# Slot tags for the residual rows of the output projection, and the points where the second norm and router of earlier row blocks run among the last output-projection chunks

A Trainium2 kernel in Tile, reviewed for correctness before it was run.

## The reference

~~~python
import math
import jax, jax.numpy as jnp
from jax import lax
import numpy as np
D_MODEL = 2048
BATCH = 1
SEQ = 1024
DEPTH = 1
GRID_W = 64
CTX_LEN = 256
N_MOD = 6
ATT_HEADS = 8
ATT_HEAD_DIM = 64
ATT_V_DIM = 2 * ATT_HEAD_DIM
QK_WIDTH = ATT_HEADS * 2 * ATT_HEAD_DIM
ATT_WIDTH = ATT_HEADS * ATT_V_DIM
Q_BLOCK = 128
ROPE_BASE = 10000.0
AXIS_ROT = ATT_HEAD_DIM // 2
POOL_WINDOWS = (2, 4, 8, 16)
POOL_GROUPS = len(POOL_WINDOWS)
POOL_WIDTH = D_MODEL // 4
POOL_GROUP_DIM = POOL_WIDTH // POOL_GROUPS
CONV_WIDTH = D_MODEL // 4
CONV_K = 3
MIX_WIDTH = ATT_WIDTH + POOL_WIDTH + CONV_WIDTH
IN_WIDTH = 2 * QK_WIDTH + ATT_WIDTH + POOL_WIDTH + 3 * CONV_WIDTH
SPLIT_POINTS = (QK_WIDTH, 2 * QK_WIDTH, 2 * QK_WIDTH + ATT_WIDTH,
                2 * QK_WIDTH + ATT_WIDTH + POOL_WIDTH,
                2 * QK_WIDTH + ATT_WIDTH + POOL_WIDTH + CONV_WIDTH,
                2 * QK_WIDTH + ATT_WIDTH + POOL_WIDTH + 2 * CONV_WIDTH)
N_EXPERTS = 16
EXPERT_FF = 1024
CAP_FACTOR = 2
EPS = 1e-6
kernel_name = 'hybrid_parallel_group_dit_block'
def rmsnorm(x, g):
    x32 = x.astype(jnp.float32)
    y = x32 * lax.rsqrt(jnp.mean(x32 * x32, axis=-1, keepdims=True) + EPS)
    return y.astype(x.dtype) * g
def modulate(h, shift, scale):
    return h * (1.0 + scale) + shift
def axial_rope_tables(row, col, dtype):
    inv = 1.0 / (ROPE_BASE ** (jnp.arange(0, AXIS_ROT, 2, dtype=jnp.float32) / AXIS_ROT))
    ang = jnp.concatenate([row[:, None].astype(jnp.float32) * inv,
                           col[:, None].astype(jnp.float32) * inv], axis=-1)
    return jnp.cos(ang).astype(dtype), jnp.sin(ang).astype(dtype)
def apply_rope(x, cos, sin):
    c = cos[None, :, None, None, :]
    s = sin[None, :, None, None, :]
    x1, x2 = x[..., :ATT_HEAD_DIM // 2], x[..., ATT_HEAD_DIM // 2:]
    return jnp.concatenate([x1 * c - x2 * s, x1 * s + x2 * c], axis=-1)
def split_groups(u):
    B, n, _ = u.shape
    q, k, v, p, gb, gc, xin = jnp.split(u, SPLIT_POINTS, axis=-1)
    q = q.reshape(B, n, ATT_HEADS, 2, ATT_HEAD_DIM)
    k = k.reshape(B, n, ATT_HEADS, 2, ATT_HEAD_DIM)
    v = v.reshape(B, n, ATT_HEADS, ATT_V_DIM)
    return q, k, v, p, gb, gc, xin
def diff_attn_core(q, k, v, lam):
    s = jnp.einsum('bqhmd,bkhmd->bhmqk', q, k).astype(jnp.float32) * (ATT_HEAD_DIM ** -0.5)
    a = jax.nn.softmax(s, axis=-1)
    w = (a[:, :, 0] - lam * a[:, :, 1]).astype(v.dtype)
    return jnp.einsum('bhqk,bkhe->bqhe', w, v)
def diff_attn_blocked(q, k, v, lam):
    B, n = q.shape[:2]
    nb = n // Q_BLOCK
    qb = q.reshape(B, nb, Q_BLOCK, ATT_HEADS, 2, ATT_HEAD_DIM).transpose(1, 0, 2, 3, 4, 5)
    o = lax.map(lambda qblk: diff_attn_core(qblk, k, v, lam), qb)
    return o.transpose(1, 0, 2, 3, 4).reshape(B, n, ATT_HEADS, ATT_V_DIM)
def pool_mix(p, pool_w, pool_scale):
    B, n, _ = p.shape
    p32 = p.astype(jnp.float32)
    cs = jnp.concatenate([jnp.zeros((B, 1, POOL_WIDTH), jnp.float32), jnp.cumsum(p32, axis=1)], axis=1)
    t = jnp.arange(n)
    feats = []
    for g, w in enumerate(POOL_WINDOWS):
        lo = jnp.clip(t - w // 2, 0, n)
        hi = jnp.clip(t + w - w // 2, 0, n)
        sl = slice(g * POOL_GROUP_DIM, (g + 1) * POOL_GROUP_DIM)
        cnt = (hi - lo).astype(jnp.float32)[None, :, None]
        feats.append((cs[:, hi, sl] - cs[:, lo, sl]) / cnt - p32[..., sl])
    f = jnp.stack(feats, axis=2).astype(p.dtype)
    y = jnp.einsum('bngc,gcd->bngd', f, pool_w).reshape(B, n, POOL_WIDTH)
    return y * pool_scale
def conv_mix(gb, gc, xin, conv_w):
    z = gc * xin
    zp = jnp.pad(z, ((0, 0), (1, 1), (0, 0)))
    y = zp[:, :-2] * conv_w[0] + zp[:, 1:-1] * conv_w[1] + zp[:, 2:] * conv_w[2]
    return gb * y
def mixer_output(att, p, gb, gc, xin, subln_g, lam_init, pool_w, pool_scale, conv_w, w_out):
    B, n = att.shape[:2]
    a = (rmsnorm(att, subln_g) * (1.0 - lam_init)).reshape(B, n, ATT_WIDTH)
    y = jnp.concatenate([a, pool_mix(p, pool_w, pool_scale), conv_mix(gb, gc, xin, conv_w)], axis=-1)
    return y @ w_out
def expert_choice_ffn(h, w_router, w_gate, w_up, w_down):
    B, n, D = h.shape
    cap = CAP_FACTOR * n // N_EXPERTS
    aff = jax.nn.softmax((h @ w_router).astype(jnp.float32), axis=-1)
    g, idx = lax.top_k(aff.transpose(0, 2, 1), cap)
    xg = jax.vmap(lambda hb, ib: hb[ib])(h, idx)
    a = jnp.einsum('becd,edf->becf', xg, w_gate)
    u = jnp.einsum('becd,edf->becf', xg, w_up)
    y = jnp.einsum('becf,efd->becd', jax.nn.silu(a) * u, w_down) * g[..., None].astype(h.dtype)
    return jax.vmap(lambda ib, yb: jnp.zeros((n, D), yb.dtype).at[ib.reshape(-1)].add(yb.reshape(-1, D)))(idx, y)
def setup_inputs(seed: int = 0) -> dict:
    key = jax.random.key(seed)
    ks = jax.random.split(key, 24)
    nrm = lambda k, s: jax.random.normal(k, s, jnp.float32)
    D, L = D_MODEL, DEPTH
    return {
        'x': nrm(ks[0], (BATCH, SEQ, D)),
        'c': nrm(ks[1], (BATCH, D)),
        'ctx': nrm(ks[2], (BATCH, CTX_LEN, D)),
        'c_ctx': nrm(ks[3], (D,)),
        'w_ada': nrm(ks[4], (L, D, N_MOD * D)) * (0.5 * D ** -0.5),
        'b_ada': nrm(ks[5], (L, N_MOD * D)) * 0.02,
        'norm1_g': 1.0 + 0.02 * nrm(ks[6], (L, D)),
        'norm2_g': 1.0 + 0.02 * nrm(ks[7], (L, D)),
        'w_in': nrm(ks[8], (L, D, IN_WIDTH)) * D ** -0.5,
        'w_out': nrm(ks[9], (L, MIX_WIDTH, D)) * MIX_WIDTH ** -0.5,
        'lambda_q1': 0.1 * nrm(ks[10], (L, ATT_HEAD_DIM)),
        'lambda_k1': 0.1 * nrm(ks[11], (L, ATT_HEAD_DIM)),
        'lambda_q2': 0.1 * nrm(ks[12], (L, ATT_HEAD_DIM)),
        'lambda_k2': 0.1 * nrm(ks[13], (L, ATT_HEAD_DIM)),
        'subln_g': 1.0 + 0.02 * nrm(ks[14], (L, ATT_V_DIM)),
        'pool_w': nrm(ks[15], (L, POOL_GROUPS, POOL_GROUP_DIM, POOL_GROUP_DIM)) * POOL_GROUP_DIM ** -0.5,
        'pool_scale': 1.0 + 0.1 * nrm(ks[16], (L, POOL_WIDTH)),
        'conv_w': nrm(ks[17], (L, CONV_K, CONV_WIDTH)) * CONV_K ** -0.5,
        'w_router': nrm(ks[18], (L, D, N_EXPERTS)) * D ** -0.5,
        'w_gate': nrm(ks[19], (L, N_EXPERTS, D, EXPERT_FF)) * D ** -0.5,
        'w_up': nrm(ks[20], (L, N_EXPERTS, D, EXPERT_FF)) * D ** -0.5,
        'w_down': nrm(ks[21], (L, N_EXPERTS, EXPERT_FF, D)) * EXPERT_FF ** -0.5,
        'final_g': 1.0 + 0.02 * nrm(ks[22], (D,)),
    }
def reference(x, c, ctx, c_ctx, w_ada, b_ada, norm1_g, norm2_g, w_in, w_out, lambda_q1, lambda_k1,
              lambda_q2, lambda_k2, subln_g, pool_w, pool_scale, conv_w, w_router, w_gate, w_up, w_down,
              final_g):
    B, n, D = x.shape
    rows = n // GRID_W
    row = jnp.repeat(jnp.arange(rows), GRID_W)
    col = jnp.tile(jnp.arange(GRID_W), rows)
    cos, sin = axial_rope_tables(row, col, x.dtype)
    sc = jax.nn.silu(c)
    scc = jax.nn.silu(c_ctx)
    xc = ctx
    for l in range(DEPTH):
        last = l == DEPTH - 1
        mod_x = (sc @ w_ada[l] + b_ada[l]).reshape(B, N_MOD, 1, D)
        mod_c = (scc @ w_ada[l] + b_ada[l]).reshape(N_MOD, D)
        lam_init = 0.8 - 0.6 * math.exp(-0.3 * l)
        lam = (jnp.exp(jnp.sum(lambda_q1[l] * lambda_k1[l]).astype(jnp.float32))
               - jnp.exp(jnp.sum(lambda_q2[l] * lambda_k2[l]).astype(jnp.float32)) + lam_init)
        hx = modulate(rmsnorm(x, norm1_g[l]), mod_x[:, 0], mod_x[:, 1])
        hc = modulate(rmsnorm(xc, norm1_g[l]), mod_c[0], mod_c[1])
        qx, kx, vx, px, bx, cx, ix = split_groups(hx @ w_in[l])
        qc, kc, vc, pc, bc, ccg, ic = split_groups(hc @ w_in[l])
        qx = apply_rope(qx, cos, sin)
        kx = apply_rope(kx, cos, sin)
        k_all = jnp.concatenate([kc, kx], axis=1)
        v_all = jnp.concatenate([vc, vx], axis=1)
        att_x = diff_attn_blocked(qx, k_all, v_all, lam)
        mix_x = mixer_output(att_x, px, bx, cx, ix, subln_g[l], lam_init, pool_w[l], pool_scale[l],
                             conv_w[l], w_out[l])
        x = x + mod_x[:, 2] * mix_x
        h2 = modulate(rmsnorm(x, norm2_g[l]), mod_x[:, 3], mod_x[:, 4])
        x = x + mod_x[:, 5] * expert_choice_ffn(h2, w_router[l], w_gate[l], w_up[l], w_down[l])
        if not last:
            att_c = diff_attn_core(qc, kc, vc, lam)
            mix_c = mixer_output(att_c, pc, bc, ccg, ic, subln_g[l], lam_init, pool_w[l], pool_scale[l],
                                 conv_w[l], w_out[l])
            xc = xc + mod_c[2] * mix_c
            h2c = modulate(rmsnorm(xc, norm2_g[l]), mod_c[3], mod_c[4])
            xc = xc + mod_c[5] * expert_choice_ffn(h2c, w_router[l], w_gate[l], w_up[l], w_down[l])
    return rmsnorm(x, final_g)
_drawn_inputs = setup_inputs
def setup_inputs(seed=0):
    import zlib
    import numpy as np
    out = dict(_drawn_inputs(seed))
    spreads = {}
    factors = {'norm1_g': 6.595,
     'norm2_g': 28.19,
     'lambda_q1': 200.0,
     'lambda_k1': 2.9,
     'lambda_q2': 47.152,
     'lambda_k2': 25.696,
     'subln_g': 174.259,
     'pool_scale': 22.465,
     'final_g': 22.914,
     'ctx': 2.851,
     'c_ctx': 4.211}
    for name, (base, spread) in spreads.items():
        noise = np.random.default_rng([zlib.crc32(name.encode()), seed]).standard_normal(out[name].shape)
        drawn = base * np.exp(spread * noise) if base else spread * noise
        out[name] = __import__('jax').numpy.asarray(drawn.astype(out[name].dtype))
    for name, factor in factors.items():
        out[name] = (out[name] * factor).astype(out[name].dtype)
    return out
~~~

## The kernel before

This version deadlocked:

~~~text
DeadlockException: Deadlock detected!
Tile x1r_19902 (needed by I-19903, InstDMACopy from kernel.py::760) is waiting for a slot of tag 'x1' of pool 'ln' (bufs=2); all of that tag's slots are held by x1_19580, x1_19582.
Tile es_t_21108 (needed by I-21109, InstTensorCopy from kernel.py::834) is waiting for a slot of tag 'es' of pool 'es' (bufs=3); all of that tag's slots are held by es_t_20927, es_t_20932, es_t_20937.
Tile er_t_21111 (needed by I-21112, InstDMACopy from kernel.py::827) is waiting for a slot of tag 'er' of pool 'er' (bufs=6); all of that tag's slots are held by er_t_20940, er_t_20942, er_t_20944, er_t_20946, er_t_20948, er_t_20950.
If the tiles on a line above must be live at the same time, raise bufs= for their tag or give some of them another tag.
  line 986, in kernel: with tile.TileContext(nc) as tc:
~~~

Parts that the change does not touch are left out, as marked.

~~~python
from contextlib import ExitStack
import numpy as np
import concourse.bass as bass
import concourse.tile as tile
from concourse import mybir
from concourse._compat import with_exitstack
F32 = mybir.dt.float32
F32R = mybir.dt.float32r
BF16 = mybir.dt.bfloat16
I32 = mybir.dt.int32
U32 = mybir.dt.uint32
AF = mybir.ActivationFunctionType
ALU = mybir.AluOpType
AX = mybir.AxisListType.X
PSUM = bass.MemoryType.PSUM
DRAM = bass.MemoryType.DRAM
P = 128
D = 2048
KT = D // P
SEQ = 1024
CTX = 256
NKEY = CTX + SEQ
NA = 768
QB = 256
NQB = SEQ // QB
HEADS = 8
NE = 16
CAP = 128
FF = 1024
NFT = FF // P
EPS = 1e-6
POOL_WINDOWS = (2, 4, 8, 16)
OFF_Q, OFF_K, OFF_V, OFF_P, OFF_GB, OFF_GC, OFF_X = 0, 1024, 2048, 3072, 3584, 4096, 4608
LAM_INIT = 0.2
# ... lines 35 to 64 left out
class Pools:
# ... lines 66 to 68 left out
    def __call__(self, name, bufs=1, side=None, space=None):
        kw = {}
        if side:
            kw["side"] = side
        if space is not None:
            kw["space"] = space
        if space is not DRAM:
            kw["reuse_waits"] = "tile"
        g = self.tc.tile_pool(name=name, bufs=bufs, **kw)
# ... lines 78 to 86 left out
def nosync(tc, later, earlier):
    if earlier is not None:
        tc.add_manual_dep(later.ins, earlier.ins.name,
                          mybir.DependencyInfo(mybir.DependencyClass.NoSync, mybir.DependencyReason.DATA),
                          reason="accumulation groups of one bank in order")
def block_kernel(tc, I, out, dbg=None):
    nc = tc.nc
    pe, act, dve, gp, sp = nc.tensor, nc.scalar, nc.vector, nc.gpsimd, nc.sync
    mk = Pools(tc)
    dbg = dbg or {}
    def mm(o, l, r, start=True, stop=True):
        return pe.matmul(o, l, r, start=start, stop=stop, skip_group_check=True)
    dr = mk("dram", space=DRAM)
    kS = [dr.tile([2, P, NKEY], F32R, name=f"kS{h}") for h in range(HEADS)]
    qS = [[dr.tile([2, P, QB], F32R, name=f"qS{h}_{b}") for b in range(NQB)] for h in range(HEADS)]
    vS = [dr.tile([2, P, NKEY // P, P], F32R, name=f"vS{h}") for h in range(HEADS)]
    pS = [dr.tile([P, SEQ], F32, name=f"pS{g}") for g in range(4)]
    gbS = [dr.tile([P, SEQ], F32, name=f"gbS{g}") for g in range(4)]
    zS = [dr.tile([P, SEQ], F32, name=f"zS{g}") for g in range(4)]
    mixS = [dr.tile([KT, P, QB], F32, name=f"mixS{b}") for b in range(NQB)]
    ssS = [dr.tile([HEADS, QB], F32, name=f"ssS{b}") for b in range(NQB)]
    sclS = [dr.tile([HEADS * 2, P], F32, name=f"sclS{b}") for b in range(NQB)]
    rowS = dr.tile([48, P], F32, name="rowS")
    acc = dr.tile([SEQ, D], F32, name="acc")
    h2S = dr.tile([SEQ, D], F32, name="h2S")
    cp = mk("const", side="left")
    cst = cp.tile([P, 163], F32, name="cst")
# ... lines 114 to 120 left out
    vecs = adump.tile([P, 512], F32, name="vecs", tag="dump")
# ... lines 122 to 132 left out
    colA = cp.tile([P, P], F32, name="colA")
    colB = cp.tile([P, 49], F32, name="colB")
# ... lines 135 to 140 left out
    st = cp.tile([P, KT, 32], F32, name="st")
    neglam = cp.tile([P, 1], F32, name="neglam")
    mods = cp.tile([P, 6, KT], F32, name="mods")
    modc = cp.tile([P, 2, KT], F32, name="modc")
    a_x = cp.tile([P, KT], F32, name="a_x")
    a_c = cp.tile([P, KT], F32, name="a_c")
    s0C = cp.tile([P, NQB, HEADS, 2], F32, name="s0C")
    lsm = cp.tile([P, 8], F32, name="lsm")
    def hc_tile(name):
        return hC.tile([P, 4, QB], F32R, name=name, tag="hc")
    ptr = mk("ptr", bufs=1, side="left", space=PSUM)
    def tr_bank(name, pool=None):
        return (pool or ptr).tile([P, 512], F32, name=name, tag="tr")
# ... lines 154 to 173 left out
    def ada_block(m, j):
        pm = pada.tile([P, 512], F32, name="ada_ps", tag="ada")
        for hb in range(2):
            c0 = m * D + j * 512 + hb * 256
            for u in range(4):
                wt = adap.tile([P, 4, 256], F32, name="ada_w", tag="ada_w")
# ... lines 180 to 183 left out
        sb = adap.tile([P, 512], F32, name="ada_s", tag="ada_s", bufs=1)
        act.copy(sb, pm)
        pc = pada.tile([P, 512], F32, name="ada_pc", tag="ada")
# ... lines 187 to 198 left out
    xcT = xn_pool.tile([P, KT, CTX], F32, name="xcT", tag="xcT", bufs=1)
    xT = [ring.tile([P, NA], F32, name=f"xT{k}") for k in range(KT)]
    rst = cp.tile([P, 24], F32, name="rst")
    ssq = cp.tile([P, 48], F32, name="ssq")
# ... lines 203 to 210 left out
    def norm_tile(pool, src, j, name):
        xt = pool.tile([P, D], F32, name=name, tag="xn")
        sp.dma_start(xt, src)
        dump = [adump.tile([P, D // 2], BF16, name="dump", tag="dump") for _ in range(2)]
# ... lines 215 to 217 left out
    for i in range(8):
        src = I["x"][0, i * P:(i + 1) * P] if i < 6 else I["ctx"][0, (i - 6) * P:(i - 5) * P]
        xt = norm_tile(xn_pool, src, i, "xt")
        for g in range(4):
            t = pga.tile([P, 512], F32, name="trx", tag="gx1")
# ... lines 223 to 225 left out
            if i < 6:
                for q in range(4):
                    k = 4 * g + q
                    eng = act.copy if q % 2 == 0 else dve.tensor_copy
                    eng(xT[k][:, i * P:(i + 1) * P], t[:, q * P:(q + 1) * P])
            else:
                eng = act.copy if g % 2 == 0 else dve.tensor_copy
                eng(xcT[:, 4 * g:4 * g + 4, (i - 6) * P:(i - 5) * P], t.rearrange("p (k n) -> p k n", n=P))
    hx = [None] * KT
    hc = [None] * 4
    def modulate(j):
        ch, cl = hc_tile(f"hch{j}"), hc_tile(f"hcl{j}")
        hc[j] = (ch, cl)
        for q in range(4):
            k = 4 * j + q
            hi = ring.tile([P, NA], F32R, name=f"hxh{k}")
            lo = ring.tile([P, NA], F32R, name=f"hxl{k}")
# ... lines 243 to 249 left out
    def w_unit(wap, k0, c0, pool, rbufs, sbufs, lo_eng):
        r = pool.tile([P, 8, P], F32, name="w_raw", tag="w_raw", bufs=rbufs)
        sp.dma_start(r, wap[k0 * P:(k0 + 8) * P, c0:c0 + P].rearrange("(k p) n -> p k n", p=P))
        s = pool.tile([P, 2, 8, P], F32R, name="w_split", tag="w_split", bufs=sbufs)
# ... lines 254 to 257 left out
    class ChunkA:
        def __init__(self, off, with_ctx):
            self.off, self.with_ctx = off, with_ctx
            self.x1 = pga.tile([P, 512], F32, name="g_x1", tag="gx1")
            self.x2 = pga.tile([P, 256], F32, name="g_x2", tag="gx2")
            self.c = pga.tile([P, 256], F32, name="g_c", tag="gc") if with_ctx else None
            self.u = {}
        def step(self, k):
# ... lines 266 to 269 left out
            ch, cl = hc[k // 4]
            fl = lambda first, last: dict(start=(k == 0 and first), stop=(k == KT - 1 and last))
            for wl, hh, hcx, first, last in ((0, hi, ch, True, False), (0, lo, cl, False, False), (1, hi, ch, False, True)):
                w = s[:, wl, k % 8, :]
                mm(self.x1, w, hh[:, 0:512], **fl(first, last))
                mm(self.x2, w, hh[:, 512:NA], **fl(first, last))
                if self.with_ctx:
# ... lines 277 to 287 left out
    cosA = ev.tile([P, NA], F32, name="cosA")
    sinA = ev.tile([P, NA], F32, name="sinA")
    sp.dma_start(cosA, I["rope"][0, :, 0:NA])
    sp.dma_start(sinA, I["rope"][1, :, 0:NA])
    def hl_store(src, n, dst_hi, dst_lo, scale, pool, bufs):
        hi = pool.tile([P, 512], F32R, name="e_hi", tag="e_hi", bufs=bufs)
        lo = pool.tile([P, 512], F32R, name="e_lo", tag="e_lo", bufs=bufs)
        act.activation(hi[:, :n], src, AF.Copy, scale=scale)
        if scale == 1.0:
            dve.tensor_tensor(lo[:, :n], src, raw(hi[:, :n]), op=ALU.subtract)
        else:
            dve.scalar_tensor_tensor(lo[:, :n], src, scale, raw(hi[:, :n]), op0=ALU.mult, op1=ALU.subtract)
        for o, i in ((dst_hi, hi), (dst_lo, lo)):
            for dst, a, b in o:
                sp.dma_start(raw(dst), raw(i[:, a:b]))
    def rope_piece(ps, n, cos, sin, dst_hi, dst_lo, scale, pool, bufs):
        r = pool.tile([P, 512], F32, name="e_raw", tag="e_raw", bufs=2)
        act.copy(r[:, :n], ps)
        sw = pool.tile([P, 512], F32, name="e_sw", tag="e_sw", bufs=bufs)
# ... lines 307 to 310 left out
        dve.tensor_tensor(r[:, :n], r[:, :n], sw[:, :n], op=ALU.add)
        hl_store(r[:, :n], n, dst_hi, dst_lo, scale, pool, bufs)
    def evac_k(h, ps, n, tok0, cos, sin, pool, bufs):
        d = [[(kS[h][hl, :, CTX + tok0:CTX + tok0 + n], 0, n)] for hl in range(2)]
        rope_piece(ps, n, cos, sin, d[0], d[1], 1.0, pool, bufs)
    def evac_q(h, ps, n, tok0, cos, sin, pool, bufs):
        d = [[(qS[h][(tok0 + a) // QB][hl], a, a + QB) for a in range(0, n, QB)]
             for hl in range(2)]
        rope_piece(ps, n, cos, sin, d[0], d[1], 0.125, pool, bufs)
    def evac_v(h, ps, n, key0, pool, bufs):
        r = pool.tile([P, 512], F32, name="e_raw", tag="e_raw", bufs=2)
# ... lines 322 to 326 left out
        d = [[(vS[h][hl, :, kt0:kt0 + n // P, :].rearrange("p k e -> p (k e)"), 0, n)] for hl in range(2)]
        hl_store(t[:, :n], n, d[0], d[1], 1.0, pool, bufs)
    def evac_plain(ps, n, dst, pool):
        r = pool.tile([P, 512], F32, name="e_raw", tag="e_raw", bufs=2)
        act.copy(r[:, :n], ps)
        sp.dma_start(dst, r[:, :n])
    def finish_k(c, h):
        evac_k(h, c.x1, 512, 0, cosA[:, 0:512], sinA[:, 0:512], ev, 1)
        evac_k(h, c.x2, 256, 512, cosA[:, 512:NA], sinA[:, 512:NA], ev, 1)
        d = [[(kS[h][hl, :, 0:CTX], 0, CTX)] for hl in range(2)]
        hl_store(c.c, CTX, d[0], d[1], 1.0, ev, 1)
    def finish_v(c, h):
        evac_v(h, c.c, CTX, 0, ev, 1)
        evac_v(h, c.x1, 512, CTX, ev, 1)
        evac_v(h, c.x2, 256, CTX + 512, ev, 1)
    def run_chunk(off, with_ctx):
# ... lines 343 to 360 left out
    def prep_b():
        for j in range(4):
            hb.append((hc_tile(f"hbh{j}"), hc_tile(f"hbl{j}")))
        for i in range(2):
            xt = xb_pool.tile([P, D], F32, name="xt_b", tag="xn")
            sp.dma_start(xt, I["x"][0, NA + i * P:NA + (i + 1) * P])
            dump = [xb_pool.tile([P, D // 2], BF16, name="dump_b", tag="dump") for _ in range(2)]
# ... lines 368 to 370 left out
            for j in range(4):
# ... lines 372 to 376 left out
                for q in range(4):
# ... lines 378 to 380 left out
                    sc = xb_pool.tile([P, P], F32, name="xb_t", tag="xb_t", bufs=2)
                    dve.tensor_scalar(sc, tq, a_x[:, k:k + 1], mods[:, 0, k:k + 1], op0=ALU.mult, op1=ALU.add)
                    dve.tensor_tensor(lo[:, q, cs], sc, raw(hi[:, q, cs]), op=ALU.subtract)
    for h in range(HEADS):
        c = run_chunk(OFF_Q + h * P, False)
        evac_q(h, c.x1, 512, 0, cosA[:, 0:512], sinA[:, 0:512], ev, 1)
        evac_q(h, c.x2, 256, 512, cosA[:, 512:NA], sinA[:, 512:NA], ev, 1)
        next_ada()
        if h == 1:
            prep_b()
    for g in range(4):
        c = run_chunk(OFF_P + g * P, False)
        evac_plain(c.x1, 512, pS[g][:, 0:512], ev)
        evac_plain(c.x2, 256, pS[g][:, 512:NA], ev)
        c = run_chunk(OFF_GB + g * P, False)
        evac_plain(c.x1, 512, gbS[g][:, 0:512], ev)
        evac_plain(c.x2, 256, gbS[g][:, 512:NA], ev)
        c = run_chunk(OFF_GC + g * P, False)
        gcr = ev.tile([P, NA], F32, name="gcr", tag="gcr")
        act.copy(gcr[:, 0:512], c.x1)
        act.copy(gcr[:, 512:NA], c.x2)
        c = run_chunk(OFF_X + g * P, False)
        dve.tensor_tensor(gcr[:, 0:512], gcr[:, 0:512], c.x1, op=ALU.mult)
        dve.tensor_tensor(gcr[:, 512:NA], gcr[:, 512:NA], c.x2, op=ALU.mult)
        sp.dma_start(zS[g][:, 0:NA], gcr)
# ... lines 406 to 410 left out
    mrow = ev.tile([48, P], F32, name="mrow")
# ... lines 412 to 417 left out
    gm = pgm.tile([P, 512], F32, name="gm")
    psc = mk("psc", bufs=1, side="right", space=PSUM)
    sc = psc.tile([P, 2 * NKEY], F32, name="sc")
    av = psc.tile([P, 512], F32, name="av")
# ... lines 422 to 446 left out
    cosB = evB.tile([P, QB], F32, name="cosB")
    sinB = evB.tile([P, QB], F32, name="sinB")
    sp.dma_start(cosB, I["rope"][0, :, NA:SEQ])
    sp.dma_start(sinB, I["rope"][1, :, NA:SEQ])
    class EvB:
        def tile(self, shape, dt, name, tag, bufs):
            return evB.tile([P, QB], dt, name=name, tag=tag, bufs=bufs)
    evb = EvB()
    NB = SEQ - NA
# ... lines 456 to 466 left out
    def b_gc(g):
        ps = gemm256(w_in, OFF_GC + g * P, hb, (0, 1))
        gcr_b[g] = evB.tile([P, QB], F32, name="gcrb", tag="gcrb")
# ... lines 470 to 475 left out
    pw = evB.tile([P, P], F32, name="pw")
    HALO = 8
    def pool_block(g, b):
# ... lines 479 to 482 left out
        W = QB + 2 * HALO
        x = evB.tile([P, W], F32, name="pl_x", tag="pl_x", bufs=1)
        a, e = max(t0 - HALO, 0), min(t0 + QB + HALO, SEQ)
        if a > t0 - HALO:
            gp.memset(x[:, 0:HALO], 0.0)
# ... lines 488 to 490 left out
        cn = evB.tile([P, QB], F32, name="pl_c", tag="pl_c", bufs=1)
        sp.dma_start(cn, bcast(I["inv_cnt"][g, t0:t0 + QB]))
        y = evB.tile([P, W], F32, name="pl_y", tag="pl_y", bufs=2)
        gp.tensor_tensor(y[:, 1:W], x[:, 0:W - 1], x[:, 1:W], op=ALU.add)
        lo, hi, sh = 1, W, 1
        while 2 * sh < w:
            y2 = evB.tile([P, W], F32, name="pl_y", tag="pl_y", bufs=2)
# ... lines 498 to 504 left out
        o = evB.tile([P, QB], F32, name="e_out", tag="e_out", bufs=1)
        act.activation(o, t[:, 0:QB], AF.Copy, scale=psc_col[:, g:g + 1])
        sp.dma_start(mixS[b][8 + g], o)
    def conv_block(g, b):
        t0 = b * QB
        W = QB + 2
        z = evB.tile([P, W], F32, name="cv_z", tag="pl_x", bufs=1)
        a, e = max(t0 - 1, 0), min(t0 + QB + 1, SEQ)
        if a > t0 - 1:
            gp.memset(z[:, 0:1], 0.0)
# ... lines 515 to 517 left out
        gb = evB.tile([P, QB], F32, name="cv_b", tag="pl_c", bufs=1)
        sp.dma_start(gb, gbS[g][:, t0:t0 + QB])
        y = evB.tile([P, QB], F32, name="e_out", tag="e_out", bufs=1)
# ... lines 521 to 525 left out
    CH = (((0, 512), (512, 1024), (1024, 1280)), ((0, 256), (256, 768), (768, 1280)))
    def load_kv(h):
        ks = []
        for m in range(2):
            k = ksp.tile([P, 2, NKEY], F32R, name="ks", tag="ks")
# ... lines 531 to 533 left out
        vh = vsp.tile([P, NKEY // P, P], F32R, name="vh", tag="vh", bufs=2)
        vl = vsp.tile([P, NKEY // P, P], F32R, name="vl", tag="vl", bufs=1)
# ... lines 536 to 539 left out
    def att_unit(h, b, kv):
        ks, vh, vl = kv
        unit_n[0] += 1
        q = qsp.tile([P, 2, QB], F32R, name="qs", tag="qs")
# ... lines 544 to 547 left out
        for a, e in groups:
            wt.append([wring.tile([P, e - a, QB], F32R, name=f"wt{x}") for x in "hl"])
        for qt in range(2):
            es = []
            for m in range(2):
# ... lines 553 to 564 left out
                nm = asm.tile([P, 1], F32, name="nm", tag=f"nm{m}")
                dve.tensor_reduce(nm, s, axis=AX, op=ALU.max, negate=True)
                e = ep.tile([P, NKEY], F32, name=f"e{m}", tag=f"e{m}")
                if m == 0:
                    ssum = s0C[:, b, h, qt:qt + 1]
                else:
                    ssum = asm.tile([P, 1], F32, name="s1", tag="s1")
                act.activation(e, s, AF.Exp, bias=nm, scale=1.0, accum_out=ssum)
                es.append(e)
            cf = asm.tile([P, 1], F32, name="cf", tag="cf")
            dve.reciprocal(cf, ssum)
            dve.tensor_scalar(cf, cf, s0C[:, b, h, qt:qt + 1], neglam, op0=ALU.mult, op1=ALU.mult)
            dve.tensor_scalar(cf, cf, 2.0 ** 100, -(2.0 ** 100), op0=ALU.min, op1=ALU.max)
            if unit_n[0] % 2:
                dve.scalar_tensor_tensor(es[0], es[1], cf, es[0], op0=ALU.mult, op1=ALU.add)
            else:
                gp.tensor_scalar(es[1], es[1], cf, 1.0, op0=ALU.mult, op1=ALU.mult)
                gp.tensor_tensor(es[0], es[0], es[1], op=ALU.add)
            for gi, (a, e) in enumerate(groups):
                t = tr_bank("trw")
                for k in range(a, e):
                    pe.transpose(t[:, (k - a) * P:(k - a + 1) * P], es[0][:, k * P:(k + 1) * P], ident)
                tv = t[:, 0:(e - a) * P].rearrange("p (k n) -> p k n", n=P)
                hi, lo = (w[:, :, qt * P:(qt + 1) * P] for w in wt[gi])
                act.copy(hi, tv)
                dve.tensor_tensor(lo, tv, raw(hi), op=ALU.subtract)
        half = state["av_n"] % 2
        state["av_n"] += 1
        o = av[:, half * QB:(half + 1) * QB]
        n = 0
        for gi, (a, e) in enumerate(groups):
            for k in range(a, e):
                hi, lo = wt[gi][0][:, k - a, :], wt[gi][1][:, k - a, :]
                for vv, ww in ((vh, hi), (vh, lo), (vl, hi)):
                    ins = mm(o, vv[:, k, :], ww, start=(n == 0), stop=(n == 29))
                    if n == 0:
                        nosync(tc, ins, state["av_last"])
                    n += 1
        state["av_last"] = ins
        at = asm.tile([P, QB], F32, name="at", tag="at")
        act.copy(at, o)
        sp.dma_start(mixS[b][h], at)
        sq = asm.tile([P, QB], F32, name="sq", tag="sq", bufs=1)
        dve.tensor_scalar(sq, at, 2.0 ** -40, 2.0 ** 37, op0=ALU.mult, op1=ALU.min)
        dve.scalar_tensor_tensor(sq, sq, -(2.0 ** 37), sq, op0=ALU.max, op1=ALU.mult)
        t = tr_bank("trs")
        mm(t[0:1, 0:QB], onec, sq)
        row = asm.tile([1, QB], F32, name="ssrow", tag="ssrow", bufs=1)
        dve.tensor_copy(row, t[0:1, 0:QB])
        sp.dma_start(ssS[b][h:h + 1], row)
    fill = []
    for h in range(2):
        b_k(h)
        b_v(h)
    others = []
    for g in range(4):
        others += [(b_p, g), (b_gb, g), (b_gc, g), (b_x, g)]
    qs_ = [(b_q, h) for h in range(HEADS)]
    rest = others + qs_
    poolconv = []
    for g in range(4):
        for b in range(NQB):
            poolconv += [(pool_block, g, b), (conv_block, g, b)]
    sched = []
    for pr in range(4):
        seg = []
        if pr < 3:
            for h in (2 * pr + 2, 2 * pr + 3):
                seg += [(b_k, h), (b_v, h)]
        n = 5 if pr < 3 else 9
        seg += rest[:n]
        rest = rest[n:]
        sched.append(seg)
    done_gemm = set()
    for pr in range(4):
        seg = sched[pr]
        units = [(h, b) for h in (2 * pr, 2 * pr + 1) for b in range(3)]
        si = 0
        for ui, (h, b) in enumerate(units):
            if b == 0:
                kv = load_kv(h)
            att_unit(h, b, kv)
            want = (ui + 1) * len(seg) // len(units)
            while si < want:
                f, a = seg[si]
                f(a)
                if f is b_x:
                    done_gemm.add(a)
                si += 1
            for _ in range(2):
                if poolconv and poolconv[0][1] in done_gemm:
                    f, *a = poolconv.pop(0)
                    f(*a)
    while poolconv:
        f, *a = poolconv.pop(0)
        f(*a)
    mk.close("evB")
    mxp = mk("mxp", bufs=1, side="left")
    w_out = I["w_out"][0]
    def norm_scales(b):
        sm = mxp.tile([P, 6, 16], F32, name="nsm", tag="nsm", bufs=1)
        ss, r0, msk, v, rs = (sm[:, i] for i in range(5))
        ss3 = ss.rearrange("p (h q) -> p h q", q=2)
        with nc.allow_non_contiguous_dma(reason="columns of a small table"):
            for qt in range(2):
                sp.dma_start(ss3[:, :, qt], ssS[b][:, qt * P:(qt + 1) * P].rearrange("h p -> p h"))
        dve.reciprocal(r0, s0C[:, b].rearrange("p h q -> p (h q)"))
        dve.tensor_tensor(ss, ss, r0, op=ALU.mult)
        dve.tensor_tensor(ss, ss, r0, op=ALU.mult)
        dve.tensor_scalar(msk, ss, 2.0 ** 48, None, op0=ALU.is_lt)
        dve.tensor_scalar(v, ss, 2.0 ** 47, None, op0=ALU.min)
        dve.tensor_scalar(v, v, 2.0 ** 73, EPS, op0=ALU.mult, op1=ALU.add)
        gp.tensor_tensor(rs, v, mhalf, op=ALU.pow)
        dve.tensor_tensor(rs, rs, msk, op=ALU.mult)
        dve.tensor_tensor(rs, rs, r0, op=ALU.mult)
        t = tr_bank("trn")
        pe.transpose(t[0:16, 0:P], rs, ident)
        row = mxp.tile([16, P], F32, name="nrow", tag="nrow", bufs=1)
        dve.tensor_copy(row, t[0:16, 0:P])
        sp.dma_start(sclS[b], row)
    def load_scale(b, j):
        bc = mxp.tile([P, 4, QB], F32, name="nbc", tag="nbc", bufs=1)
        sp.dma_start(bc.rearrange("p h n -> p (h n)"), bcast(sclS[b][8 * j:8 * j + 8].rearrange("a n -> (a n)")))
        return bc
    def load_mix(b):
        parts = [None] * 4
        for j in (2, 3):
            parts[j] = split_mix(b, j, None)
        norm_scales(b)
        for j in (0, 1):
            parts[j] = split_mix(b, j, load_scale(b, j))
        return parts
    def split_mix(b, j, bc):
        r = mxp.tile([P, 4, QB], F32, name="mraw", tag="mraw", bufs=1)
        sp.dma_start(r, mixS[b][4 * j:4 * j + 4].rearrange("k p n -> p k n"))
        if bc is not None:
            dve.scalar_tensor_tensor(r, r, sg_col, bc, op0=ALU.mult, op1=ALU.mult)
        hi, lo = hc_tile(f"mxh{b}_{j}"), hc_tile(f"mxl{b}_{j}")
        act.copy(hi, r)
        gp.tensor_tensor(lo, r, raw(hi), op=ALU.subtract)
        return hi, lo
    x1t = {}
    bank = {}
    def out_chunk(b, f, parts, pool):
        if f == 0:
            x1t[b] = []
            for qt in range(2):
                x1 = pool.tile([P, D], F32, name="x1", tag="x1", bufs=2)
                sp.dma_start(x1, I["x"][0, b * QB + qt * P:b * QB + (qt + 1) * P])
                x1t[b].append(x1)
        ps = gemm256(w_out, f * P, parts, (1, 0))
        y = mxp.tile([P, QB], F32, name="oy", tag="oy", bufs=2)
        act.activation(y, ps, AF.Copy, scale=mods[:, 2, f:f + 1])
        if f % 2 == 0:
            bank[b] = tr_bank("tro").rearrange("p (q f n) -> p q f n", q=2, f=2)
        for qt in range(2):
            pe.transpose(bank[b][:, qt, f % 2, :], y[:, qt * P:(qt + 1) * P], ident)
        if f % 2 == 1:
            for qt in range(2):
                xs = x1t[b][qt][:, (f - 1) * P:(f + 1) * P]
                dve.tensor_tensor(xs, xs, bank[b][:, qt].rearrange("p f n -> p (f n)"), op=ALU.add)
        if f == KT - 1:
            for qt in range(2):
                sp.dma_start(acc[b * QB + qt * P:b * QB + (qt + 1) * P], x1t[b][qt])
    chunks = [(b, f) for b in range(3) for f in range(KT)]
    parts = {}
    def do_chunk(b, f, pool):
        if b not in parts:
            parts[b] = load_mix(b)
        out_chunk(b, f, parts[b], pool)
    for h in range(HEADS):
        kv = load_kv(h)
        att_unit(h, 3, kv)
        for _ in range(5):
            do_chunk(*chunks.pop(0), mxp)
    mk.close("asm", "wtp", "ep", "qsp", "vsp", "ksp", "psc")
    ln = mk("ln", bufs=1, side="right")
    pl = mk("pl", bufs=1, side="right", space=PSUM)
    tk = mk("tk", bufs=1, side="right")
    G2 = ln.tile([P, D], F32, name="G2")
    S2 = ln.tile([P, D], F32, name="S2")
    rowf = rowS.rearrange("(m k) n -> m (k n)", m=3)
    sp.dma_start(S2, bcast(rowf[0]))
    sp.dma_start(G2, bcast(rowf[1]))
    wr = ln.tile([P, KT, 32], F32, name="wr")
    dve.memset(wr, 0.0)
    sp.dma_start(wr[:, :, 0:NE], I["w_router"][0].rearrange("(k p) e -> p k e", p=P))
    affT = cp.tile([NE, SEQ], F32, name="affT")
    def ln2(b, tiles):
        h2T = ln.tile([P, KT, QB], F32, name="h2T", tag="h2T", bufs=1)
        for qt in range(2):
            j = 10 + 2 * b + qt
            rows = slice(b * QB + qt * P, b * QB + (qt + 1) * P)
            if tiles is None:
                x1 = ln.tile([P, D], F32, name="x1r", tag="x1", bufs=2)
                sp.dma_start(x1, acc[rows])
            else:
                x1 = tiles[qt]
            h2 = ln.tile([P, D], F32, name="h2", tag="h2", bufs=2)
            rms_stats(x1, j, [h2])
            dve.scalar_tensor_tensor(h2, x1, rst[:, j:j + 1], G2, op0=ALU.mult, op1=ALU.mult)
            dve.tensor_tensor(h2, h2, S2, op=ALU.add)
            sp.dma_start(h2S[rows], h2)
            for g in range(4):
                t = pl.tile([P, 512], F32, name="trh", tag="tr", bufs=4)
                for q in range(4):
                    k = 4 * g + q
                    pe.transpose(t[:, q * P:(q + 1) * P], h2[:, k * P:(k + 1) * P], ident)
                eng = act.copy if g % 2 == 0 else dve.tensor_copy
                eng(h2T[:, 4 * g:4 * g + 4, qt * P:(qt + 1) * P], t.rearrange("p (k n) -> p k n", n=P))
        rl = pl.tile([P, 512], F32, name="rl", tag="rl", bufs=2)
        for u in range(4):
            for g in range(4):
                mm(rl[32 * g:32 * g + 32, 0:QB], wr[:, 4 * u + g, :], h2T[:, 4 * u + g, :], start=(u == 0), stop=(u == 3))
        lg = ln.tile([P, QB], F32, name="lg", tag="lg", bufs=1)
        act.copy(lg, rl[:, 0:QB])
        for qt in range(2):
            r2 = pl.tile([P, 512], F32, name="rl2", tag="rl", bufs=2)
            mm(r2[:, 0:NE], lg[:, qt * P:(qt + 1) * P], sel16)
            sm = ln.tile([P, 20], F32, name="rsm", tag="rsm", bufs=2)
            dve.tensor_reduce(sm[:, 16:17], r2[:, 0:NE], axis=AX, op=ALU.max, negate=True)
            act.activation(sm[:, 0:NE], r2[:, 0:NE], AF.Exp, bias=sm[:, 16:17], scale=1.0, accum_out=sm[:, 17:18])
            dve.reciprocal(sm[:, 18:19], sm[:, 17:18])
            dve.tensor_scalar(sm[:, 0:NE], sm[:, 0:NE], sm[:, 18:19], None, op0=ALU.mult)
            r3 = pl.tile([P, 512], F32, name="rl3", tag="rl", bufs=2)
            pe.transpose(r3[0:NE, 0:P], sm[:, 0:NE], ident)
            c0 = b * QB + qt * P
            dve.tensor_copy(affT[:, c0:c0 + P], r3[0:NE, 0:P])
    chunks += [(3, f) for f in range(KT)]
    lnq = [0, 1, 2]
    n = 0
    while chunks:
        b, f = chunks.pop(0)
        do_chunk(b, f, mxp if b < 3 else ln)
        n += 1
        if lnq and lnq[0] < b and f % 6 == 4 and b == 3 or (lnq and lnq[0] < min(b, 2) and f == 12):
            ln2(lnq.pop(0), None)
    while lnq:
        ln2(lnq.pop(0), None)
    mk.close("mxp", "wB", "hC")
    er = mk("er", bufs=6, side="left")
    es_ = mk("es", bufs=3, side="left")
    ln2(3, x1t[3])
    units = []
    for e in range(NE):
        for k in range(KT // 2):
            units.append((e, "g", k))
            units.append((e, "u", k))
        for half in range(2):
            for k in range(4):
                units.append((e, "d", (half, k)))
    def unit_src(u):
        e, kind, k = u
        if kind == "d":
            half, kk = k
            return I["w_down"][0, e, kk * 256:(kk + 1) * 256, half * 1024:(half + 1) * 1024]
        return I["w_gate" if kind == "g" else "w_up"][0, e, k * 256:(k + 1) * 256, :]
    raws, splits = {}, {}
    PRE = 6
    def fetch(i):
        if i < len(units) and i not in raws:
            r = er.tile([P, 2, 1024], F32, name="er_t", tag="er")
            sp.dma_start(r, unit_src(units[i]).rearrange("(k p) n -> p k n", p=P))
            raws[i] = r
    def split(i):
        if i < len(units) and i not in splits:
            fetch(i)
            r = raws[i]
            s = es_.tile([P, 2, 2, 1024], F32R, name="es_t", tag="es")
            act.copy(s[:, 0], r)
            if i % 3 == 2:
                gp.tensor_tensor(s[:, 1], r, raw(s[:, 0]), op=ALU.subtract)
            else:
                dve.tensor_tensor(s[:, 1], r, raw(s[:, 0]), op=ALU.subtract)
            splits[i] = s
    for i in range(3):
        split(i)
    for i in range(3, 3 + PRE):
        fetch(i)
    work = tk.tile([NE, SEQ], F32, name="work")
    vals = tk.tile([NE, CAP], F32, name="vals")
    idxu = tk.tile([NE, CAP], U32, name="idxu")
    idxf = tk.tile([NE, CAP], F32, name="idxf")
    src = affT
    for r in range(CAP // 8):
        v8 = vals[:, 8 * r:8 * r + 8]
        dve.max(v8, src)
        dve.max_index(idxu[:, 8 * r:8 * r + 8], v8, src)
        if r < CAP // 8 - 1:
            dve.match_replace(work, v8, src, -1.0)
        src = work
    dve.tensor_copy(idxf, idxu)
    gT = cp.tile([P, NE], F32, name="gT")
    idxT = cp.tile([P, NE], I32, name="idxT")
    t = pl.tile([P, 512], F32, name="trk", tag="rl", bufs=2)
    pe.transpose(t[:, 0:NE], idxf, ident[0:NE, 0:NE])
    pe.transpose(t[:, NE:2 * NE], vals, ident[0:NE, 0:NE])
    dve.tensor_copy(idxT, t[:, 0:NE])
    dve.tensor_copy(gT, t[:, NE:2 * NE])
    if "aff" in dbg:
        sp.dma_start(dbg["aff"], affT)
        sp.dma_start(dbg["idx"], idxT)
        sp.dma_start(dbg["gT"], gT)
        sp.dma_start(dbg["mods"], mods)
        sp.dma_start(dbg["neglam"], neglam)
    mk.close("tk", "ln", "pl")
    mk.close("pgm", "ptr")
    ex = mk("ex", bufs=1, side="right")
    pgu = mk("pgu", bufs=1, side="left", space=PSUM)
    pdn = mk("pdn", bufs=1, side="left", space=PSUM)
    pet = mk("pet", bufs=2, side="left", space=PSUM)
    M5 = ex.tile([P, D], F32, name="M5")
    sp.dma_start(M5, bcast(rowf[2]))
    FG = ex.tile([P, D], F32, name="FG")
    sp.dma_start(FG, bcast(I["final_g"]))
    def gather(e):
        xg = ex.tile([P, D], F32, name="xg", tag="xg", bufs=1)
        gp.indirect_dma_start(out=xg, out_offset=None, in_=h2S,
                              in_offset=bass.IndirectOffsetOnAxis(ap=idxT[:, e:e + 1], axis=0))
        return xg
    def transpose_split(x, n, hi, lo):
        for g in range(n // 4):
            t = pet.tile([P, 512], F32, name="tre", tag="tr")
            for q in range(4):
                k = 4 * g + q
                pe.transpose(t[:, q * P:(q + 1) * P], x[:, k * P:(k + 1) * P], ident)
            tv = t.rearrange("p (k n) -> p k n", n=P)
            act.copy(hi[:, 4 * g:4 * g + 4], tv)
            dve.tensor_tensor(lo[:, 4 * g:4 * g + 4], tv, raw(hi[:, 4 * g:4 * g + 4]), op=ALU.subtract)
    def final_rows(x, j, y):
        rms_stats(x, j, [y])
        dve.scalar_tensor_tensor(y, x, rst[:, j:j + 1], FG, op0=ALU.mult, op1=ALU.mult)
    ui = 0
    xg = gather(0)
    for e in range(NE):
        xh = ex.tile([P, KT, P], F32R, name="xh", tag="xh", bufs=1)
        xl = ex.tile([P, KT, P], F32R, name="xl", tag="xl", bufs=1)
        transpose_split(xg, KT, xh, xl)
        if e + 1 < NE:
            xg = gather(e + 1)
        gu = [pgu.tile([P, 1024], F32, name=f"gu{i}", tag=f"gu{i}") for i in range(2)]
        for k2 in range(KT // 2):
            for w in range(2):
                split(ui)
                fetch(ui + PRE)
                s = splits.pop(ui)
                raws.pop(ui)
                ui += 1
                for kk in range(2):
                    k = 2 * k2 + kk
                    for lhs, wl, first, last in ((xh, 0, True, False), (xh, 1, False, False), (xl, 0, False, True)):
                        for c in range(2):
                            mm(gu[w][:, c * 512:(c + 1) * 512], lhs[:, k, :], s[:, wl, kk, c * 512:(c + 1) * 512],
                               start=(k == 0 and first), stop=(k == KT - 1 and last))
        hs = ex.tile([P, FF], F32, name="hs", tag="hs", bufs=1)
        act.activation(hs, gu[0], AF.Silu)
        dve.tensor_tensor(hs, hs, gu[1], op=ALU.mult)
        hh = ex.tile([P, NFT, P], F32R, name="hh", tag="hh", bufs=1)
        hl = ex.tile([P, NFT, P], F32R, name="hl", tag="hl", bufs=1)
        transpose_split(hs, NFT, hh, hl)
        y = ex.tile([P, D], F32, name="y", tag="y", bufs=2)
        last = e == NE - 1
        if last:
            for i in range(8):
                xf = ex.tile([P, D], F32, name="xf", tag="xg", bufs=1)
                sp.dma_start(xf, acc[i * P:(i + 1) * P])
                yf = ex.tile([P, D], F32, name="yf", tag="yf", bufs=1)
                final_rows(xf, i, yf)
                sp.dma_start(out[i * P:(i + 1) * P], yf)
            xr = ex.tile([P, D], F32, name="xr", tag="xg", bufs=1)
            gp.indirect_dma_start(out=xr, out_offset=None, in_=acc,
                                  in_offset=bass.IndirectOffsetOnAxis(ap=idxT[:, e:e + 1], axis=0))
        for half in range(2):
            dn = pdn.tile([P, 1024], F32, name="dn", tag="dn")
            for k2 in range(4):
                split(ui)
                fetch(ui + PRE)
                s = splits.pop(ui)
                raws.pop(ui)
                ui += 1
                for kk in range(2):
                    k = 2 * k2 + kk
                    for lhs, wl, first, fin in ((hh, 0, True, False), (hh, 1, False, False), (hl, 0, False, True)):
                        for c in range(2):
                            mm(dn[:, c * 512:(c + 1) * 512], lhs[:, k, :], s[:, wl, kk, c * 512:(c + 1) * 512],
                               start=(k == 0 and first), stop=(k == NFT - 1 and fin))
            hsl = slice(half * 1024, (half + 1) * 1024)
            dve.scalar_tensor_tensor(y[:, hsl], dn, gT[:, e:e + 1], M5[:, hsl], op0=ALU.mult, op1=ALU.mult)
# ... lines 953 to 957 left out
        else:
            yo = ex.tile([P, D], F32, name="yo", tag="yf", bufs=1)
# ... lines 960 to 973 left out
_INS = ["x", "c", "ctx", "c_ctx", "w_ada", "b_ada", "norm1_g", "norm2_g", "w_in", "w_out", "lambda_q1",
        "lambda_k1", "lambda_q2", "lambda_k2", "subln_g", "pool_w", "pool_scale", "conv_w", "w_router",
        "w_gate", "w_up", "w_down", "final_g"]
def kernel(**inputs):
# ... lines 978 to 982 left out
    aps = {n: nc.dram_tensor("in_" + n, a.shape, mybir.dt.from_np(a.dtype), kind="ExternalInput").ap()
           for n, a in arrays.items()}
    out = nc.dram_tensor("out_0", (SEQ, D), F32, kind="ExternalOutput").ap()
# ... lines 986 to 990 left out
~~~

## The change

The last row block's residual tiles stay in SBUF from the output projection until its second norm reads them, so they get a tag of their own in the `ln` pool. The tiles that reload earlier blocks from `acc` keep tag `x1`. The three earlier blocks' norm and router passes are placed at fixed chunk counts, so their vector and scalar work spreads over the remaining output-projection matmuls.

~~~diff
--- before.py
+++ after.py
@@ -708,9 +708,9 @@
     def out_chunk(b, f, parts, pool):
         if f == 0:
             x1t[b] = []
             for qt in range(2):
-                x1 = pool.tile([P, D], F32, name="x1", tag="x1", bufs=2)
+                x1 = pool.tile([P, D], F32, name="x1", tag="x1" if pool is mxp else "x1q", bufs=2)
                 sp.dma_start(x1, I["x"][0, b * QB + qt * P:b * QB + (qt + 1) * P])
                 x1t[b].append(x1)
         ps = gemm256(w_out, f * P, parts, (1, 0))
         y = mxp.tile([P, QB], F32, name="oy", tag="oy", bufs=2)
@@ -796,9 +796,9 @@
     while chunks:
         b, f = chunks.pop(0)
         do_chunk(b, f, mxp if b < 3 else ln)
         n += 1
-        if lnq and lnq[0] < b and f % 6 == 4 and b == 3 or (lnq and lnq[0] < min(b, 2) and f == 12):
+        if n in (4, 10, 16):
             ln2(lnq.pop(0), None)
     while lnq:
         ln2(lnq.pop(0), None)
     mk.close("mxp", "wB", "hC")
~~~

## The check

The check is the build for the chip, then a run in the instruction-level simulator with its race detector on. The run must end, and the outputs must be finite and agree with the reference within bounds. The ways it can end:

A. it passes
B. a data race: two accesses to the same memory (SBUF, PSUM or DRAM) that nothing orders, a PSUM bank conflict among them
C. a semaphore race: a wait that different increments can meet, or an increment or clear that is not ordered with a wait and can change what the wait sees
D. deadlock or hang: instructions wait on each other for ever, whether the build finds the cycle, the simulator stops, or the run times out
E. NaN or inf turns up in an output or on the way
F. wrong values: finite, but they differ from the reference by more than the check allows
G. a read of memory that was never written or still holds another tile's data, or an access out of bounds
H. the build refuses the kernel: no space, an operand or instruction that the hardware rules do not allow, or a check of the builder such as low-precision accumulation
I. the chip stops the program with an error

## The review, before the run

**Slots of `x1` and `x1q`.** In the earlier version the two tiles of b=3 took both slots of tag `x1` in `ln` at chunk (3,0). They are held until `ln2(3, x1t[3])`, yet `ln2(1, None)` asked for the same tag at (3,4). That closes the reported cycle.

Now `"x1" if pool is mxp else "x1q"` gives b=3 its own two slots. Tag `x1` of `ln` serves only `x1r`, two tiles per `ln2` call, each free after its `scalar_tensor_tensor` into `h2`. `mxp` is the object passed for b<3, so the identity test is sound.

**The other two deadlock lines.** `es_t_21108` is `split(3)` and `er_t_21111` is `fetch(9)`, both inside the expert loop.
- `split(3)` needs the matmuls of unit 0, which need `xg`, `idxT`, `affT` and so every `ln2`. These two waits follow from the first.
- Prefetch count: 0..2 are split into three `es` slots, and raws 3..8 fill six `er` slots.
- At ui=3, `split(3)` takes the slot that unit 0's matmuls free. `fetch(9)` then takes the slot that `split(3)` frees. The order is consistent.

**Trip counts.** The head loop pops 8 × 5 = 40 of 48 chunks, which leaves (2,8)..(2,15). Sixteen more are appended, so n runs 1..24.
- n=4 is (2,11) and runs `ln2(0)`; n=10 is (3,1) and runs `ln2(1)`; n=16 is (3,7) and runs `ln2(2)`.
- The `acc` rows of b=2 are stored at (2,15), n=8, before `ln2(2)` reads them. Those of b=0 and b=1 are stored in the head loop.
- There are three pops for three entries, so `lnq.pop(0)` never meets an empty list.
- `acc` is a DRAM tile, so the store and the reload are ordered.

**PSUM.** `ptr` and `pgm` take one bank each; `pl` takes 4 (`tr`) plus 2 (`rl`), eight in all. `ln2` uses only `pl`. All three insertion points fall on odd f, after `bank[b]` has been consumed. `rl`, `r2` and `r3` rotate over two slots, and each is read before the third is needed. The four groups in `rl` use separate quadrants and write all 128 partitions. In the expert phase `pgu` 4, `pdn` 2 and `pet` 2 again make eight.

**SBUF space, the place that deserves the least trust.** The new tag adds 16 KiB per partition to `ln`.
- `ln`: G2 8, S2 8, wr 2, h2T 16, x1 16, x1q 16, h2 16, lg 1, rsm about 0.25, so about 83 KiB. `tk` adds 5.5, which makes the right side about 89 KiB.
- With `er` 48 and `es` 48 on the left and about 9 for `const`, the sum is about 194 KiB. The Trainium skill's page "SBUF — State Buffer" gives about 208 KiB usable on trn2, so this fits with about 14 KiB spare.
- Before `mxp`, `wB` and `hC` close: `const` 9, `hC` probably 8 × 4 = 32, `mxp` about 27 and the right side 89 make 157, which leaves about 51 for `wB`. At 4 KiB per raw tile and 8 per split tile, even four of each (48) would fit.
- The buffer counts of `hC` and `wB` are not shown. The attention pools share the right side with the same left pools and look at least comparable in size, which supports the fit.

**Lifetimes.** `x1t[3]` is read by the store to `acc` and by `ln2(3)`, both before `mk.close("tk", "ln", "pl")`. `ex` reuses that region with tile waits. `hc` slots for b=3 wait for (2,15), which depends on nothing later. In the last expert `xf`, `xr` and `yf` rotate through single slots, each consumed before the next is written.

**Numerics.** No arithmetic changes. `rst` columns reach 17 of 24. Each `affT` column range is written once per block and tile.

Remaining doubt lies in the omitted pool sizes, and in later code that this version of the schedule had not reached because it deadlocked first.

Chances: A 0.68, B 0.03, C 0.01, D 0.09, E 0.02, F 0.05, G 0.02, H 0.09, I 0.01.

Forecast: A.

## The result

The version passed the check.

## Why

**The tag that deadlocked.** In the earlier version, tag `x1` of `ln` had two slots and two kinds of user.
- In code order, the reloads of `ln2(0, None)`, run at (2,12) by the old condition, use the tag first and free it. The two `x1` tiles of b=3 come next, at chunk (3,0). They are the holders, `x1_19580` and `x1_19582`.
- The next tile of that tag is the first reload in `ln2(1, None)`, run at (3,4) by the old condition `f % 6 == 4 and b == 3`. It is the waiter, `x1r_19902`.
- The holders are last read in `ln2(3, x1t[3])`, later still. That call writes tiles of tag `h2`, which are first written in code order, so they come after the `h2` tiles of `ln2(1)`. Those need `x1r`, and the cycle closes.

The new line is `tag="x1" if pool is mxp else "x1q"`. Within `ln`, tag `x1` now serves only reloads, and each is freed when its own block's norm has read it. Tag `x1q` serves exactly two tiles, both from (3,0), and `bufs=2` holds both.

**The other two lines of the message.** Splits 0..2 take three `es` slots before the expert loop, and raws 3..8 take the six `er` slots. At `ui` = 3 the loop asks for `split(3)` and then `fetch(9)`. `split(3)` waits for unit 0's matmuls, which need `idxT`, then `affT`, then every `ln2`. `fetch(9)` waits for `split(3)` to free raw 3. Both follow from the first wait, and no line of either pool changed.

**The new trigger.** The head loop pops 8 × 5 = 40 of 48 chunks, so (2,8)..(2,15) remain and sixteen are appended: 24 trips.
- n = 4, 10 and 16 are (2,11), (3,1) and (3,7).
- There are three pops for three entries of `lnq`, so `lnq.pop(0)` never meets an empty list.
- Rows of b=0 and b=1 reach `acc` in the head loop. Rows of b=2 are stored at (2,15), n = 8.
- `ln2(2)` runs at n = 16, so its `sp.dma_start(x1, acc[rows])` comes after that store in the code. The tracking of `acc` orders the two.

**PSUM and space.** `ptr` 1, `pgm` 1 and `pl` 4 + 2 make eight banks, and the printed lines of `ln2` take PSUM tiles from `pl` alone. The new tag costs 2 × 8 KiB per partition in `ln`. The build accepted it, but how much room is left is not shown.

**Small slips that would break it (not run).**
- `bufs=1` on `x1q`: the second tile of b=3 would wait for the first. At (3,1) the add for `qt` = 1 could not run, the one `tr` slot of `ptr` would stay held, and the remaining chunks would stop. That is a deadlock again.
- A third trigger below n = 8: `ln2(2)` would load rows of `acc` that nothing had yet written.
- A fourth number from 1 to 24 in the tuple: `pop(0)` on an empty list while the kernel is traced.
- Too few numbers would still norm every block, since `while lnq:` runs the rest.

**What the evidence leaves open.** The two edits were run only together. By the order above, the new trigger with the old tag would still deadlock, because `ln2(1)` at (3,1) follows (3,0). The new tag with the old trigger has no cycle that can be found here. Neither was run, and no timing is shown, so what the new placement gains is unknown.

## On a chip

The Trainium skill's page "ScalarE: Activation LUTs" measures `exp` off by up to 165 ULP on inputs in [1,2), and computes up to 187 ULP over [-10,10] from the tables. Nothing shown says how closely the simulator follows that table, so on a chip `AF.Exp` in attention and in the router could shift values and, for near-equal affinities, the 128 rows chosen per expert. No chip run is shown.

## The review in hindsight

The review was right, and its forecast rests mainly on two counts. One is that `x1q` has exactly two tiles for two slots. The other is the trip table that puts `ln2(2)` at n = 16, after the store at n = 8. It also traced the `es` and `er` lines of the message to `split(3)` and `fetch(9)` and showed that they follow from the first wait, so they did not count as separate faults.

One link is missing. "They are held until `ln2(3, x1t[3])`, yet `ln2(1, None)` asked for the same tag" names holder and waiter, but does not say why `ln2(3)` could not run first. Other ready work may be reordered, and the splits and raws that already held slots show that work later in the code was scheduled ahead. The link is `tag="h2"`: its tiles are first written in code order, which puts `ln2(3)` behind `ln2(1)`. Without it the old cycle is not proved. The cure does not need it: it rests on the slot counts.

The space figures for `hC` and `wB` were estimates over lines left out and were marked as such; the 27 for `mxp` agrees with its printed tiles. The build bears out that the pools fit, not the figures.

## What to carry to other kernels

When a tile must outlive several later users of its tag, give it a tag of its own, and count the tiles written to each tag against its `bufs`. In a deadlock message, put holder and waiter in code order and find what keeps the holder's last reader behind the waiter, a data dependency or a second tag; here it was the tag `h2`. Waits listed beside it may only follow from the first. When calls move to counted trips, write out which trip each number is and check that the data it reloads is stored at an earlier one.
